# A change to a kernel

A Trainium2 kernel in Tile for eight cores. Each change is traced through the code before it is run; then its result is given, and at the end why.

## The reference

~~~python
import math
import jax, jax.numpy as jnp
from jax import lax
import numpy as np
D_MODEL = 1024
BATCH = 1
SEQ = 256
DEPTH = 2
D_MIX = D_MODEL
DIFF_HEADS = 4
DIFF_QK_DIM = D_MIX // 16
DIFF_V_DIM = 2 * DIFF_QK_DIM
RET_HEADS = 4
RET_K_DIM = D_MIX // 16
RET_V_DIM = D_MIX // 8
D_FF = ((8 * D_MODEL // 3 + 255) // 256) * 256
Q_BLOCK = 128
RET_CHUNK = 128
NORM_EPS = 1e-6
HALF_STEP = 0.5
LAMBDA_INIT_STD = 0.1
DIFF_QK_W = DIFF_HEADS * 2 * DIFF_QK_DIM
DIFF_V_W = DIFF_HEADS * DIFF_V_DIM
RET_QK_W = RET_HEADS * RET_K_DIM
RET_V_W = RET_HEADS * RET_V_DIM
IN_COLS = 2 * DIFF_QK_W + DIFF_V_W + 2 * RET_QK_W + 2 * RET_V_W
OUT_ROWS = DIFF_V_W + RET_V_W
kernel_name = 'hymba_diffattn_retention_macaron'
def rmsnorm(x, g):
    xf = x.astype(jnp.float32)
    y = xf * lax.rsqrt(jnp.mean(xf * xf, axis=-1, keepdims=True) + NORM_EPS)
    return (y * g.astype(jnp.float32)).astype(x.dtype)
def head_rms(x):
    return x * lax.rsqrt(jnp.mean(x * x, axis=-1, keepdims=True) + NORM_EPS)
def swiglu(x, w_gate, w_up, w_down):
    return (jax.nn.silu(x @ w_gate) * (x @ w_up)) @ w_down
def alibi_slopes(n_heads):
    return jnp.asarray(2.0 ** (-8.0 * np.arange(1, n_heads + 1) / n_heads), dtype=jnp.float32)
def retention_log_decay(n_heads):
    return jnp.asarray(np.log(1.0 - 2.0 ** (-5.0 - np.arange(n_heads))), dtype=jnp.float32)
def diff_heads(t, B, S):
    return jnp.transpose(t.reshape(B, S, DIFF_HEADS, 2, DIFF_QK_DIM), (0, 2, 3, 1, 4))
def diff_attention(q, k, v, lam, lam_init, subln_g):
    B, H, _, S, d = q.shape
    dv = v.shape[-1]
    nb = S // Q_BLOCK
    scale = d ** -0.5
    slopes = alibi_slopes(H)
    key_pos = jnp.arange(S)
    q_blocks = jnp.moveaxis(q.reshape(B, H, 2, nb, Q_BLOCK, d), 3, 0)
    g = subln_g.astype(jnp.float32)
    def block(args):
        idx, qb = args
        q_pos = idx * Q_BLOCK + jnp.arange(Q_BLOCK)
        dist = (q_pos[:, None] - key_pos[None, :]).astype(jnp.float32)
        bias = -slopes[:, None, None] * dist
        s = jnp.einsum('bhcqd,bhckd->bhcqk', qb, k).astype(jnp.float32) * scale + bias[None, :, None]
        s = jnp.where(dist >= 0, s, -jnp.inf)
        p = jax.nn.softmax(s, axis=-1)
        probs = p[:, :, 0] - lam * p[:, :, 1]
        o = jnp.einsum('bhqk,bhkv->bhqv', probs.astype(v.dtype), v).astype(jnp.float32)
        return head_rms(o) * g * (1.0 - lam_init)
    out = lax.map(block, (jnp.arange(nb), q_blocks))
    return jnp.transpose(out, (1, 0, 3, 2, 4)).reshape(B, S, H * dv)
def retention(q, k, v):
    B, S, H, dk = q.shape
    dv = v.shape[-1]
    C = RET_CHUNK
    N = S // C
    lg = retention_log_decay(H)
    q = q.reshape(B, N, C, H, dk)
    k = k.reshape(B, N, C, H, dk) * (dk ** -0.5)
    v = v.reshape(B, N, C, H, dv)
    pos = jnp.arange(C, dtype=jnp.float32)
    rel = pos[:, None] - pos[None, :]
    intra = jnp.where(rel >= 0, jnp.exp(lg[:, None, None] * rel), 0.0)
    scores = jnp.einsum('bnihd,bnjhd->bnhij', q, k) * intra
    inner = jnp.einsum('bnhij,bnjhv->bnihv', scores, v)
    tail = jnp.exp(lg[:, None] * (C - 1.0 - pos))
    kv = jnp.einsum('bnjhd,bnjhv,hj->nbhdv', k, v, tail)
    chunk_decay = jnp.exp(lg * C)[None, :, None, None]
    def step(state, kv_n):
        return state * chunk_decay + kv_n, state
    _, prev = lax.scan(step, jnp.zeros(kv.shape[1:], kv.dtype), kv)
    head = jnp.exp(lg[:, None] * (pos + 1.0))
    cross = jnp.einsum('bnihd,nbhdv,hi->bnihv', q, prev, head)
    o = (inner + cross).astype(jnp.float32)
    return head_rms(o).reshape(B, S, H * dv)
def setup_float32(seed: int = 0) -> dict:
    key = jax.random.key(0)
    ks = jax.random.split(key, 20)
    f32 = jnp.float32
    def normal(k, shape, scale):
        return jax.random.normal(k, shape, f32) * scale
    def gain(k, shape):
        return 1.0 + 0.02 * jax.random.normal(k, shape, f32)
    return {
        'x': normal(ks[0], (BATCH, SEQ, D_MODEL), 1.0),
        'norm_ffn1': gain(ks[1], (DEPTH, D_MODEL)),
        'w1_gate': normal(ks[2], (DEPTH, D_MODEL, D_FF), D_MODEL ** -0.5),
        'w1_up': normal(ks[3], (DEPTH, D_MODEL, D_FF), D_MODEL ** -0.5),
        'w1_down': normal(ks[4], (DEPTH, D_FF, D_MODEL), D_FF ** -0.5),
        'norm_mix': gain(ks[5], (DEPTH, D_MODEL)),
        'w_in': normal(ks[6], (DEPTH, D_MODEL, IN_COLS), D_MODEL ** -0.5),
        'lambda_q1': normal(ks[7], (DEPTH, DIFF_QK_DIM), LAMBDA_INIT_STD),
        'lambda_k1': normal(ks[8], (DEPTH, DIFF_QK_DIM), LAMBDA_INIT_STD),
        'lambda_q2': normal(ks[9], (DEPTH, DIFF_QK_DIM), LAMBDA_INIT_STD),
        'lambda_k2': normal(ks[10], (DEPTH, DIFF_QK_DIM), LAMBDA_INIT_STD),
        'diff_subln': gain(ks[11], (DEPTH, DIFF_V_DIM)),
        'w_out': normal(ks[12], (DEPTH, OUT_ROWS, D_MODEL), OUT_ROWS ** -0.5),
        'norm_ffn2': gain(ks[13], (DEPTH, D_MODEL)),
        'w2_gate': normal(ks[14], (DEPTH, D_MODEL, D_FF), D_MODEL ** -0.5),
        'w2_up': normal(ks[15], (DEPTH, D_MODEL, D_FF), D_MODEL ** -0.5),
        'w2_down': normal(ks[16], (DEPTH, D_FF, D_MODEL), D_FF ** -0.5),
        'norm_final': gain(ks[17], (D_MODEL,)),
    }
def reference_float32(x, norm_ffn1, w1_gate, w1_up, w1_down, norm_mix, w_in, lambda_q1, lambda_k1, lambda_q2, lambda_k2, diff_subln, w_out, norm_ffn2, w2_gate, w2_up, w2_down, norm_final):
    B, S, _ = x.shape
    split_at = np.cumsum([DIFF_QK_W, DIFF_QK_W, DIFF_V_W, RET_QK_W, RET_QK_W, RET_V_W]).tolist()
    for l in range(DEPTH):
        x = x + HALF_STEP * swiglu(rmsnorm(x, norm_ffn1[l]), w1_gate[l], w1_up[l], w1_down[l])
        h = rmsnorm(x, norm_mix[l])
        proj = h @ w_in[l]
        dq, dk, dv, rq, rk, rv, rg = jnp.split(proj, split_at, axis=-1)
        lam_init = 0.8 - 0.6 * math.exp(-0.3 * l)
        lam = (jnp.exp(jnp.sum(lambda_q1[l].astype(jnp.float32) * lambda_k1[l].astype(jnp.float32)))
               - jnp.exp(jnp.sum(lambda_q2[l].astype(jnp.float32) * lambda_k2[l].astype(jnp.float32)))
               + lam_init)
        v_heads = jnp.transpose(dv.reshape(B, S, DIFF_HEADS, DIFF_V_DIM), (0, 2, 1, 3))
        o_diff = diff_attention(diff_heads(dq, B, S), diff_heads(dk, B, S), v_heads, lam, lam_init, diff_subln[l])
        o_ret = retention(rq.reshape(B, S, RET_HEADS, RET_K_DIM),
                          rk.reshape(B, S, RET_HEADS, RET_K_DIM),
                          rv.reshape(B, S, RET_HEADS, RET_V_DIM))
        o_ret = jax.nn.silu(rg.astype(jnp.float32)) * o_ret
        mixed = jnp.concatenate([o_diff, o_ret], axis=-1).astype(x.dtype)
        x = x + mixed @ w_out[l]
        x = x + HALF_STEP * swiglu(rmsnorm(x, norm_ffn2[l]), w2_gate[l], w2_up[l], w2_down[l])
    return rmsnorm(x, norm_final)
_drawn_inputs = setup_float32
def setup_float32(seed=0):
    import zlib
    import numpy as np
    out = dict(_drawn_inputs(seed))
    spreads = {}
    factors = {'norm_ffn1': 3.58,
     'lambda_q2': 4.459,
     'diff_subln': 13.26,
     'norm_ffn2': 5.569,
     'norm_final': 8.251}
    for name, (base, spread) in spreads.items():
        noise = np.random.default_rng([zlib.crc32(name.encode()), seed]).standard_normal(out[name].shape)
        drawn = base * np.exp(spread * noise) if base else spread * noise
        out[name] = __import__('jax').numpy.asarray(drawn.astype(out[name].dtype))
    for name, factor in factors.items():
        out[name] = (out[name] * factor).astype(out[name].dtype)
    return out
def setup_inputs():
    return {k: jnp.asarray(v).astype(jnp.bfloat16) for k, v in setup_float32(0).items()}
def reference(**inputs):
    out = reference_float32(**{k: v.astype(jnp.float32) for k, v in inputs.items()})
    return jax.tree.map(lambda v: v.astype(jnp.bfloat16), out)
~~~

## The kernel

This version passes the check below.

~~~python
import math
import ml_dtypes
import numpy as np
import concourse.bass as bass
from concourse import mybir
from contextlib import ExitStack
ACT = mybir.ActivationFunctionType
ALU = mybir.AluOpType
AX = mybir.AxisListType
BF = mybir.dt.bfloat16
F32 = mybir.dt.float32
I32 = mybir.dt.int32
I16 = mybir.dt.int16
P = 128
D = 1024
KT = 8
FS = 352
FCH = ((0, 128), (128, 128), (256, 96))
DEPTH = 2
EPS = 1e-6
GROUPS = [list(range(8))]
ALL8 = ("core_a", "core_b", "hbm")
BANKS = 6
def input_shard_spec():
    return {
        "w1_gate": (None, None, ALL8),
        "w1_up": (None, None, ALL8),
        "w1_down": (None, ALL8, None),
        "w2_gate": (None, None, ALL8),
        "w2_up": (None, None, ALL8),
        "w2_down": (None, ALL8, None),
        "w_out": (None, ALL8, None),
        "norm_mix": (None, ALL8),
        "norm_ffn2": (None, ALL8),
        "norm_final": (ALL8,),
    }
def _tables():
    i = np.arange(P)[:, None].astype(np.float64)
    j = np.arange(P)[None, :].astype(np.float64)
    mb = np.zeros((8, P, 2 * P), np.float32)
    ft = np.zeros((8, P, 2 * P + 8), np.float32)
    for c in range(8):
        h = c % 4
        if c < 4:
            slope = 2.0 ** (-8.0 * (h + 1) / 4)
            mb[c, :, :P] = -slope * (P + i - j)
            mb[c, :, P:] = np.where(i >= j, -slope * (i - j), -1e30)
            ft[c, :, 2 * P + 1] = 1.0
            ft[c, :, 2 * P + 2] = -1.0
            for l in range(DEPTH):
                ft[c, :, 2 * P + 3 + l] = 1.0 - (0.8 - 0.6 * math.exp(-0.3 * l))
        else:
            lg = np.float64(np.float32(np.log(1.0 - 2.0 ** (-5.0 - h))))
            mb[c, :, P:] = np.where(i >= j, 0.0, -1e30)
            ft[c, :, :P] = np.exp(lg * (P + j - i))
            ft[c, :, P : 2 * P] = np.where(j >= i, np.exp(lg * np.maximum(j - i, 0)), 0.0)
            ft[c, :, 2 * P] = 1.0
    return mb.astype(ml_dtypes.bfloat16), ft
class Op:
    __slots__ = ("eng", "dur", "reads", "writes", "fn", "ready", "lat", "deps", "users", "psum", "start", "end", "cp", "idx", "prio")
LAT = {"PE": 200, "DVE": 130, "ACT": 150, "POOL": 0}
class Plan:
    def __init__(self):
        self.ops = []
        self.writers = {}
        self.prio = 0
        self.psum_of = {}
    def op(self, eng, dur, reads, writes, fn, ready=0, psum=()):
        o = Op()
        o.eng, o.dur, o.fn, o.ready = eng, dur, fn, ready
        o.idx = len(self.ops)
        o.prio = self.prio
        o.deps = set()
        for k in reads:
            assert k in self.writers, k
            o.deps.update(self.writers[k])
        for k in writes:
            self.writers.setdefault(k, []).append(o)
        o.psum = [k for k in psum]
        o.users = []
        o.reads, o.writes = reads, writes
        o.lat = LAT.get(eng, 0)
        for k in (*reads, *writes):
            if k.startswith("p:"):
                self.psum_of.setdefault(k, []).append(o)
        for d in o.deps:
            d.users.append(o)
        self.ops.append(o)
        return o
    def schedule(self):
        for o in reversed(self.ops):
            o.cp = o.dur + max([u.cp + o.lat for u in o.users], default=0)
        done = []
        pending = list(self.ops)
        ndep = {o: len(o.deps) for o in pending}
        ready = [o for o in pending if not ndep[o]]
        free = {}
        live = {}
        started = set()
        while ready:
            best = None
            for o in ready:
                t = max([o.ready, free.get(o.eng, 0)] + [d.end + (d.lat if d.eng != o.eng or o.eng != "PE" else 0) for d in o.deps])
                new = [k for k in o.psum if k not in live]
                if new:
                    held = [k for k in live if k in self.psum_of]
                    ends = []
                    for k in held:
                        us = self.psum_of[k]
                        ends.append(max(u.end for u in us) + 150 if all(u in started for u in us) else float("inf"))
                    ends.sort()
                    over = len([e for e in ends if e > t]) + len(new) - BANKS
                    if over > 0:
                        e = [e for e in ends if e > t][over - 1]
                        if e == float("inf"):
                            continue
                        t = e
                key = (t + 60 * o.prio, -o.cp)
                if best is None or key < best[0]:
                    best = (key, t, o)
            assert best is not None, "no PSUM bank"
            _, t, o = best
            ready.remove(o)
            for k in o.psum:
                live.setdefault(k, True)
            for k in [k for k in live if all(u in started and u.end <= t for u in self.psum_of[k])]:
                del live[k]
            for k in o.psum:
                live.setdefault(k, True)
            o.start, o.end = t, t + o.dur
            free[o.eng] = o.end
            started.add(o)
            done.append(o)
            for u in o.users:
                ndep[u] -= 1
                if not ndep[u]:
                    ready.append(u)
        assert len(done) == len(self.ops)
        done.sort(key=lambda o: (o.start, o.idx))
        return done
def mm_ns(n):
    return n / 2.4 + 3
def dve_ns(n):
    return 62 + 1.04 * n
def act_ns(n, ptr=0):
    return 55 + 0.833 * n + 93 * ptr
XCHG = 1250
def kernel(tc, ins, outs):
    nc = tc.nc
    x, out = ins["x"], outs[0]
    mb_np, ft_np = _tables()
    mb_d = nc.inline_tensor(mb_np, name="score_bias_tab")
    ft_d = nc.inline_tensor(ft_np, name="decay_flag_tab")
    id_d = nc.inline_tensor(np.eye(P).astype(ml_dtypes.bfloat16), name="ident_bf_tab")
    idf_d = nc.inline_tensor(np.eye(P).astype(np.float32), name="ident_f_tab")
    with ExitStack() as es:
        cst = es.enter_context(tc.sbuf_pool(name="cst", bufs=1))
        wp = es.enter_context(tc.sbuf_pool(name="wp", bufs=1))
        xc = es.enter_context(tc.sbuf_pool(name="xc", bufs=1))
        wk = es.enter_context(tc.sbuf_pool(name="wk", bufs=1))
        pacc = es.enter_context(tc.psum_pool(name="pacc", bufs=1))
        ps = es.enter_context(tc.psum_pool(name="ps", bufs=BANKS))
        xrow = [xc.tile([P, D], BF, name=f"xrow{h}") for h in range(2)]
        ident = cst.tile([P, P], BF, name="ident")
        identf = cst.tile([P, P], F32, name="identf")
        gl = cst.tile([13, P], BF, name="gl")
        mb = cst.tile([P, 2 * P], BF, name="mb")
        ft = cst.tile([P, 2 * P + 8], F32, name="ft")
        xcol = [xc.tile([P, P], BF, name=f"xcol{h}") for h in range(2)]
        row1 = cst.tile([1, 7 * 128], BF, name="row1")
        why = "a function of the core index, in 0..7"
        def within(v, lo, hi):
            return nc.s_assert_within(v, lo, hi, skip_runtime_bounds_check_because=why)
        WGU = {}
        WDN = {}
        WIN = {}
        WOUT = {}
        def load_ffn(l, which, step, engs):
            g, u, d = (ins[f"w{which}_{s}"] for s in ("gate", "up", "down"))
            wt = wp.tile([P, KT, 2, FS], BF, name=f"wgu{which}{l}")
            wd = wp.tile([P, 3, D], BF, name=f"wdn{which}{l}")
            n = 0
            for s, w in enumerate((g, u)):
                for k in range(0, KT, step):
                    engs[n % len(engs)].dma_start(out=wt[:, k : k + step, s, :], in_=w[l].rearrange("(k p) f -> p k f", p=P)[:, k : k + step, :])
                    n += 1
            for c, (f0, fn) in enumerate(FCH):
                for q in range(0, D, 512):
                    engs[0].dma_start(out=wd[:fn, c, q : q + 512], in_=d[l, f0 : f0 + fn, q : q + 512])
            WGU[which, l], WDN[which, l] = wt, wd
        def load_mix(l, step):
            wt = wp.tile([P, KT, 4, P], BF, name=f"win{l}")
            wo = wp.tile([P, D], BF, name=f"wo{l}")
            src = ins["w_in"][l].rearrange("(k p) f -> p k f", p=P)
            for n, o in enumerate((oq, ok, ov, og)):
                for k in range(0, KT, step):
                    nc.sync.dma_start(out=wt[:, k : k + step, n, :], in_=src[:, k : k + step, bass.ds(o, P)])
            for q in range(0, D, 512):
                nc.sync.dma_start(out=wo[:, q : q + 512], in_=ins["w_out"][l, :, q : q + 512])
            WIN[l], WOUT[l] = wt, wo
        with tc.manual_schedule(engines={mybir.EngineType.SP}):
            nc.scalar.preload_act_table_set("exp_and_others")
            nc.scalar.dma_start(out=ident[:], in_=id_d[:, :])
            nc.scalar.dma_start(out=gl[0:8, :], in_=ins["norm_ffn1"][0].rearrange("(k p) -> k p", p=P))
            for h in range(2):
                nc.sync.dma_start(out=xrow[h][:], in_=x[0, h * P : (h + 1) * P, :])
            load_ffn(0, 1, 2, (nc.sync, nc.scalar))
            pid = within(nc.sync.partition_id(), 0, 7)
            ret = within(nc.sync.snap(pid >> 2), 0, 1)
            loc = within(nc.sync.snap(pid & 3), 0, 3)
            oq_ = nc.sync.snap(ret * 1536 + loc * 128 - ret * loc * 64)
            oq = within(oq_, 0, 1728)
            ok = within(nc.sync.snap(oq_ + 512 - ret * 256), 256, 1984)
            ov = within(nc.sync.snap(pid * 128 + 1024 + ret * 512), 1024, 2432)
            og = within(nc.sync.snap(pid * 128 + 2048), 2048, 2944)
            for h in range(2):
                nc.sync.dma_start(out=xcol[h][:], in_=x[0, h * P : (h + 1) * P, bass.ds(pid * P, P)])
            nc.sync.dma_start(out=gl[8:9, :], in_=ins["norm_ffn1"][1:2, bass.ds(pid * P, P)])
            nc.sync.dma_start(out=gl[9:11, :], in_=ins["norm_mix"][:, :])
            nc.sync.dma_start(out=gl[11:13, :], in_=ins["norm_ffn2"][:, :])
            load_mix(0, 4)
            nc.sync.dma_start(out=mb[:], in_=mb_d[bass.ds(pid, 1)].rearrange("a p f -> (a p) f"))
            nc.sync.dma_start(out=ft[:], in_=ft_d[bass.ds(pid, 1)].rearrange("a p f -> (a p) f"))
            for n, nm in enumerate(("lambda_q1", "lambda_k1", "lambda_q2", "lambda_k2")):
                nc.sync.dma_start(out=row1[:, n * 128 : n * 128 + 128], in_=ins[nm].rearrange("(o l) d -> o (l d)", o=1))
            nc.sync.dma_start(out=row1[:, 512:768], in_=ins["diff_subln"].rearrange("(o l) d -> o (l d)", o=1))
            nc.sync.dma_start(out=row1[:, 768:896], in_=ins["norm_final"].rearrange("(o d) -> o d", o=1))
            nc.sync.dma_start(out=identf[:], in_=idf_d[:, :])
            load_ffn(0, 2, 1, (nc.sync,))
            load_ffn(1, 1, 1, (nc.sync,))
            load_mix(1, 2)
            load_ffn(1, 2, 1, (nc.sync,))
        a2a_out = {}
        ag_out = {}
        for b in range(6):
            for h in range(2):
                a2a_out[b, h] = xc.tile([P, 8, P], BF, name=f"a2o{b}{h}")
                ag_out[b, h] = xc.tile([P, 8, P + 2], I16, name=f"ago{b}{h}")
        shared = [t[:] for t in a2a_out.values()] + [t[:] for t in ag_out.values()]
        plan = Plan()
        op = plan.op
        T = {}
        def sb(name, shape, dt=F32, tag=None):
            if name not in T:
                T[name] = wk.tile(list(shape), dt, name=(tag or name).replace(":", "_"), tag=tag or name)
            return T[name]
        def pt(name, shape):
            if name not in T:
                T[name] = ps.tile(list(shape), F32, name="bank", tag="bank")
            return T[name]
        racc = [pacc.tile([P, P], F32, name=f"racc{h}") for h in range(2)]
        V, S, T_ = nc.vector, nc.scalar, nc.tensor
        def flat(ap):
            return ap.rearrange("p a b -> p (a b)")
        with tc.collective(replica_groups=GROUPS, shared_outs=shared, sems=24) as cc:
            sem_it = iter(cc.sems)
            def send(src_key, dst_key, dst, src, **kw):
                def fn():
                    s = next(sem_it)
                    inc = cc.remote_dma_broadcast_einops(dst, src(), remote_sem=s, **kw)
                    cc.wait_inc(s, inc, acquire=[dst])
                o = op("POOL", 40, [src_key], ["sent:" + dst_key], fn)
                op("WIRE", 740, ["sent:" + dst_key], [dst_key], lambda: None).lat = 750
            def newton(n, h, m_key, m, want):
                y0, y1 = (lambda: sb(f"y0{n}{h}", [P, 1])), (lambda: sb(f"y1{n}{h}", [P, 1]))
                t0, t1 = (lambda: sb(f"t0{n}{h}", [P, 1])), (lambda: sb(f"t1{n}{h}", [P, 1]))
                k = m_key + ":n"
                op("DVE", 69, [m_key], [k + "0"], lambda: V.tensor_scalar(
                    out=y0()[:].bitcast(I32), in0=m().bitcast(I32), scalar1=-0.5, scalar2=float(0x5F3759DF), op0=ALU.mult, op1=ALU.add))
                op("DVE", 69, [k + "0"], [k + "1"], lambda: V.scalar_tensor_tensor(
                    out=t0()[:], in0=y0()[:], scalar=m(), in1=y0()[:], op0=ALU.mult, op1=ALU.mult))
                op("DVE", 69, [k + "1"], [k + "2"], lambda: V.tensor_scalar(
                    out=t0()[:], in0=t0()[:], scalar1=-0.5, scalar2=1.5, op0=ALU.mult, op1=ALU.add))
                op("DVE", 69, [k + "2"], [k + "3"], lambda: V.tensor_mul(y1()[:], y0()[:], t0()[:]))
                op("DVE", 69, [k + "3"], [k + "4"], lambda: V.scalar_tensor_tensor(
                    out=t1()[:], in0=y1()[:], scalar=m(), in1=y1()[:], op0=ALU.mult, op1=ALU.mult))
                op("DVE", 69, [k + "4"], [k + "5"], lambda: V.tensor_scalar(
                    out=t1()[:], in0=t1()[:], scalar1=-0.5, scalar2=1.5, op0=ALU.mult, op1=ALU.add))
                for key, f in want:
                    op("DVE", 69, [k + "5"], [key], lambda key=key, f=f: V.scalar_tensor_tensor(
                        out=sb(key, [P, 1], tag=key.split("@")[0])[:], in0=y1()[:], scalar=f, in1=t1()[:], op0=ALU.mult, op1=ALU.mult))
            def c_tile(name, shape, dt=F32):
                T[name] = cst.tile(list(shape), dt, name=name)
                return T[name]
            ones1 = c_tile("ones1", [P, 1], BF)
            onesr = c_tile("onesr", [1, P], BF)
            onesf = c_tile("onesf", [1, P])
            gcol = c_tile("gcol", [P, 13])
            def f():
                V.memset(ones1[:], 1.0)
                V.memset(onesr[:], 1.0)
                V.memset(onesf[:], 1.0)
            op("DVE", 200, [], ["ones"], f)
            op("PE", 100, [], ["p:gp0"], lambda: T_.matmul(pt("p:gp0", [P, 8])[:], lhsT=gl[0:8, :], rhs=ident[:8, :8], start=True, stop=True),
               ready=2300, psum=["p:gp0"])
            op("DVE", 80, ["p:gp0"], ["gcol0"], lambda: V.tensor_copy(gcol[:, 0:8], T["p:gp0"][:]))
            op("PE", 100, [], ["p:gp1"], lambda: T_.matmul(pt("p:gp1", [P, 13])[:], lhsT=gl[:], rhs=ident[:13, :13], start=True, stop=True),
               ready=9000, psum=["p:gp1"])
            op("DVE", 80, ["p:gp1"], ["gcol"], lambda: V.tensor_copy(gcol[:, 8:13], T["p:gp1"][:, 8:13]))
            pr = c_tile("pr", [1, 2, 128])
            ls = c_tile("ls", [1, 4])
            le = c_tile("le", [P, 4])
            lam = c_tile("lam", [P, 2])
            gvb = [c_tile(f"gvb{l}", [P, P]) for l in range(2)]
            cf = [c_tile(f"cf{l}", [P, 2]) for l in range(2)]
            gfb = c_tile("gfb", [P, P])
            def f():
                V.tensor_mul(pr[:, 0, :], row1[:, 0:128], row1[:, 128:256])
                V.tensor_mul(pr[:, 1, :], row1[:, 256:384], row1[:, 384:512])
                V.tensor_reduce(out=ls[:], in_=pr[:].rearrange("p a (l d) -> p (a l) d", d=64), axis=AX.X, op=ALU.add)
            op("DVE", 900, [], ["ls"], f, ready=15500)
            op("PE", 100, ["ls", "ones"], ["p:lp"], lambda: T_.matmul(pt("p:lp", [P, 4])[:], lhsT=onesf[:], rhs=ls[:], start=True, stop=True), psum=["p:lp"])
            op("ACT", 80, ["p:lp"], ["le"], lambda: S.activation(le[:], T["p:lp"][:], ACT.Exp))
            op("PE", 200, ["ones"], ["p:bp"], lambda: T_.matmul(pt("p:bp", [P, 384])[:], lhsT=onesr[:], rhs=row1[:, 512:896], start=True, stop=True),
               ready=15500, psum=["p:bp"])
            def f():
                V.tensor_sub(lam[:], le[:, 0:2], le[:, 2:4])
                for l in range(2):
                    V.tensor_copy(cf[l][:, 0:1], ft[:, 257:258])
                    V.tensor_scalar(out=cf[l][:, 1:2], in0=lam[:, l : l + 1], scalar1=0.8 - 0.6 * math.exp(-0.3 * l),
                                    scalar2=ft[:, 258:259], op0=ALU.add, op1=ALU.mult)
            op("DVE", 600, ["le"], ["cf"], f)
            for l in range(2):
                op("DVE", 200, ["p:bp"], ["gvb"], lambda l=l: V.tensor_scalar(
                    out=gvb[l][:], in0=T["p:bp"][:, l * P : (l + 1) * P], scalar1=ft[:, 259 + l : 260 + l], scalar2=None, op0=ALU.mult))
            op("DVE", 200, ["p:bp"], ["gfb"], lambda: V.tensor_copy(gfb[:], T["p:bp"][:, 256:384]))
            def xslice(b, h, k):
                if b == 0:
                    return T[f"xT0{h}"][:, k, :]
                return ag_out[b - 1, h][:, k, 0:P].bitcast(BF)
            def first(h):
                for k in range(KT):
                    pk = f"p:x{k}{h}"
                    op("PE", 110, [], [pk], lambda k=k, pk=pk: T_.matmul(
                        pt(pk, [P, P])[:], lhsT=xrow[h][:, k * P : (k + 1) * P], rhs=ident[:], start=True, stop=True),
                       ready=2900 + 700 * h, psum=[pk])
                    dst = lambda k=k: sb(f"xT0{h}", [P, KT, P], BF)[:, k, :]
                    if k % 2:
                        op("ACT", act_ns(P, 1), [pk, "gcol0"], [f"in0{h}"], lambda k=k, pk=pk, dst=dst: S.activation(
                            dst(), T[pk][:], ACT.Copy, scale=gcol[:, k : k + 1]))
                    else:
                        op("DVE", dve_ns(P), [pk, "gcol0"], [f"in0{h}"], lambda k=k, pk=pk, dst=dst: V.tensor_scalar(
                            out=dst(), in0=T[pk][:], scalar1=gcol[:, k : k + 1], scalar2=None, op0=ALU.mult))
                op("ACT", 1000, [], [f"ss0{h}"], lambda: S.activation(
                    sb(f"junk{h}", [P, D], BF)[:], xrow[h][:], ACT.Square, scale=1.0 / 32, accum_out=sb(f"ss0{h}", [P, 1])[:]), ready=2900 + 700 * h)
                op("DVE", 69, [f"ss0{h}"], [f"m0{h}"], lambda: V.tensor_scalar(
                    out=sb(f"m{h}", [P, 1])[:], in0=sb(f"ss0{h}", [P, 1])[:], scalar1=EPS, scalar2=None, op0=ALU.add))
                op("PE", 110, [], [f"acc{h}"], lambda: T_.matmul(racc[h][:], lhsT=xcol[h][:], rhs=ident[:], start=True, stop=True), ready=8500)
            def mean_sq(b, h):
                op("DVE", 75, [f"in{b}{h}"], [f"m{b}{h}"], lambda: V.tensor_reduce(
                    out=sb(f"m{h}", [P, 1])[:], in_=flat(ag_out[b - 1, h][:, :, P : P + 2].bitcast(F32)), axis=AX.X, op=ALU.add))
            def emit_y(b, h, rs_key):
                y = lambda: sb(f"y{h}", [P, 8, P], BF)
                op("DVE", dve_ns(512), [f"p:y0{b}{h}", rs_key], [f"y{b}{h}"], lambda: V.tensor_scalar(
                    out=flat(y()[:])[:, 0:512], in0=T[f"p:y0{b}{h}"][:], scalar1=T[rs_key][:], scalar2=None, op0=ALU.mult))
                op("ACT", act_ns(512, 1), [f"p:y1{b}{h}", rs_key], [f"y{b}{h}"], lambda: S.activation(
                    flat(y()[:])[:, 512:1024], T[f"p:y1{b}{h}"][:], ACT.Copy, scale=T[rs_key][:]))
            def ffn(b, l, which, h, wready):
                wt, wd = WGU[which, l], WDN[which, l]
                u = f"{b}{h}"
                if b:
                    mean_sq(b, h)
                newton("x", h, f"m{u}", lambda: sb(f"m{h}", [P, 1])[:], [(f"rh{h}@{u}", 0.5)])
                rh = f"rh{h}@{u}"
                op("DVE", 69, [rh], [f"rq{h}@{u}"], lambda: V.tensor_mul(sb(f"rq{h}@{u}", [P, 1], tag=f"rq{h}")[:], T[rh][:], T[rh][:]))
                def mms(i, pk):
                    def fn():
                        t = pt(pk, [P, FS])
                        for k in range(KT):
                            T_.matmul(t[:], lhsT=xslice(b, h, k), rhs=wt[:, k, i, :], start=k == 0, stop=k == KT - 1)
                    return fn
                op("PE", 8 * mm_ns(FS), [f"in{u}"], [f"p:g{u}"], mms(0, f"p:g{u}"), psum=[f"p:g{u}"], ready=wready)
                op("PE", 8 * mm_ns(FS), [f"in{u}"], [f"p:u{u}"], mms(1, f"p:u{u}"), psum=[f"p:u{u}"], ready=wready + (1500 if wready else 0))
                th, tg, a, aT = (lambda: sb(f"th{h}", [P, FS])), (lambda: sb(f"tg{h}", [P, FS])), (lambda: sb(f"a{h}", [P, FS], BF)), (lambda: sb(f"aT{h}", [P, 3, P], BF))
                op("ACT", act_ns(FS, 1), [f"p:g{u}", rh], [f"th{u}"], lambda: S.activation(th()[:], T[f"p:g{u}"][:], ACT.Tanh, scale=T[rh][:]))
                op("DVE", dve_ns(FS), [f"p:g{u}", f"th{u}"], [f"tg{u}"], lambda: V.scalar_tensor_tensor(
                    out=tg()[:], in0=th()[:], scalar=1.0, in1=T[f"p:g{u}"][:], op0=ALU.add, op1=ALU.mult))
                for c, (f0, fn) in enumerate(FCH):
                    pk = f"p:aT{c}{u}"
                    op("DVE", dve_ns(fn), [f"tg{u}", f"p:u{u}"], [f"a{c}{u}"], lambda f0=f0, fn=fn: V.tensor_mul(
                        a()[:, f0 : f0 + fn], tg()[:, f0 : f0 + fn], T[f"p:u{u}"][:, f0 : f0 + fn]))
                    op("PE", mm_ns(P), [f"a{c}{u}"], [pk], lambda f0=f0, fn=fn, pk=pk: T_.matmul(
                        pt(pk, [P, P])[:fn, :], lhsT=a()[:, f0 : f0 + fn], rhs=ident[:], start=True, stop=True), psum=[pk])
                    op("ACT", act_ns(P), [pk], [f"aT{c}{u}"], lambda c=c, fn=fn, pk=pk: S.copy(aT()[:fn, c, :], T[pk][:fn, :]))
                for c, (f0, fn) in enumerate(FCH):
                    for n in range(2):
                        pk = f"p:y{n}{u}"
                        op("PE", mm_ns(512), [f"aT{c}{u}"], [pk], lambda c=c, fn=fn, n=n, pk=pk: T_.matmul(
                            pt(pk, [P, 512])[:], lhsT=aT()[:fn, c, :], rhs=wd[:fn, c, n * 512 : n * 512 + 512], start=c == 0, stop=c == 2), psum=[pk])
                emit_y(b, h, f"rq{h}@{u}")
            def exchange(b, h, gi):
                u = f"{b}{h}"
                send(f"y{u}", f"rec{u}", a2a_out[b, h][:], lambda: T[f"y{h}"][:], rearrange="R p S f -> S p R f")
                rec = a2a_out[b, h]
                def red():
                    for s in range(8):
                        T_.matmul(racc[h][:], lhsT=rec[:, s, :], rhs=ident[:], start=False, stop=s == 7, skip_group_check=True)
                op("PE", 8 * mm_ns(P), [f"rec{u}", f"acc{h}"], [f"acc{h}", f"accw{u}"], red)
                msg = lambda: sb(f"msg{h}", [P, P + 2], I16)
                op("ACT", act_ns(P), [f"accw{u}"], [f"xsq{u}"], lambda: S.activation(sb(f"xsq{h}", [P, P], BF)[:], racc[h][:], ACT.Square, scale=1.0 / 32))
                op("DVE", dve_ns(P), [f"accw{u}", "gcol"], [f"msg{u}"], lambda: V.tensor_scalar(
                    out=msg()[:, 0:P].bitcast(BF), in0=racc[h][:], scalar1=gcol[:, gi : gi + 1], scalar2=None, op0=ALU.mult))
                pk = f"p:ss{u}"
                op("PE", 60, [f"xsq{u}", "ones"], [pk], lambda: T_.matmul(
                    pt(pk, [P, 1])[:], lhsT=T[f"xsq{h}"][:], rhs=ones1[:], start=True, stop=True), psum=[pk])
                op("DVE", 69, [pk], [f"msg{u}"], lambda: V.tensor_scalar(
                    out=msg()[:, P : P + 2].bitcast(F32), in0=T[pk][:], scalar1=EPS / 8, scalar2=None, op0=ALU.add))
                send(f"msg{u}", f"in{b + 1}{h}", ag_out[b, h][:], lambda: T[f"msg{h}"][:], repeat="R p f -> S p R f")
            def mixer(b, l, h, wready):
                wt, wo = WIN[l], WOUT[l]
                u = f"{b}{h}"
                mean_sq(b, h)
                r8, r1, rh = f"r8{h}@{u}", f"r1{h}@{u}", f"rh{h}@{u}"
                newton("x", h, f"m{u}", lambda: sb(f"m{h}", [P, 1])[:], [(r8, 0.125), (r1, 1.0), (rh, 0.5)])
                op("DVE", 69, [rh], [f"rc{u}"], lambda: V.tensor_mul(sb(f"rc{h}", [P, 1])[:], T[rh][:], ft[:, 256:257]))
                def fn():
                    t = pt(f"p:q{u}", [P, 4, P])
                    for k in range(KT):
                        T_.matmul(flat(t[:]), lhsT=xslice(b, h, k), rhs=flat(wt[:, k]), start=k == 0, stop=k == KT - 1)
                op("PE", 8 * mm_ns(512), [f"in{u}"], [f"p:q{u}"], fn, psum=[f"p:q{u}"], ready=wready)
                q = lambda i: T[f"p:q{u}"][:, i, :]
                qs, ks, qT = (lambda: sb(f"qs{h}", [P, P], BF)), (lambda: sb(f"ks{h}", [P, P], BF)), (lambda: sb(f"qT{h}", [P, P], BF))
                kT, vv = (lambda: sb(f"kT{l}", [P, 2, P], BF)), (lambda: sb(f"vv{l}", [P, 2, P], BF))
                op("DVE", dve_ns(P), [f"p:q{u}", r8], [f"qs{u}"], lambda: V.tensor_scalar(out=qs()[:], in0=q(0), scalar1=T[r8][:], scalar2=None, op0=ALU.mult))
                op("ACT", act_ns(P, 1), [f"p:q{u}", r1], [f"ks{u}"], lambda: S.activation(ks()[:], q(1), ACT.Copy, scale=T[r1][:]))
                op("PE", mm_ns(P), [f"qs{u}"], [f"p:tq{u}"], lambda: T_.matmul(pt(f"p:tq{u}", [P, P])[:], lhsT=qs()[:], rhs=ident[:], start=True, stop=True), psum=[f"p:tq{u}"])
                op("DVE", dve_ns(P), [f"p:tq{u}"], [f"qT{u}"], lambda: V.tensor_copy(qT()[:], T[f"p:tq{u}"][:]))
                op("PE", mm_ns(P), [f"ks{u}"], [f"p:tk{u}"], lambda: T_.matmul(pt(f"p:tk{u}", [P, P])[:], lhsT=ks()[:], rhs=ident[:], start=True, stop=True), psum=[f"p:tk{u}"])
                op("ACT", act_ns(P), [f"p:tk{u}"], [f"kT{l}{h}"], lambda: S.copy(kT()[:, h, :], T[f"p:tk{u}"][:]))
                op("ACT", act_ns(P, 1), [f"p:q{u}", r1], [f"vv{l}{h}"], lambda: S.activation(vv()[:, h, :], q(2), ACT.Copy, scale=T[r1][:]))
                gth, gz, comb = (lambda: sb(f"gth{h}", [P, P])), (lambda: sb(f"gz{h}", [P, P])), (lambda: sb(f"comb{h}", [P, P]))
                op("ACT", act_ns(P, 1), [f"p:q{u}", rh], [f"gth{u}"], lambda: S.activation(gth()[:], q(3), ACT.Tanh, scale=T[rh][:]))
                op("DVE", dve_ns(P), [f"p:q{u}", f"gth{u}"], [f"gz{u}"], lambda: V.scalar_tensor_tensor(
                    out=gz()[:], in0=gth()[:], scalar=1.0, in1=q(3), op0=ALU.add, op1=ALU.mult))
                op("DVE", dve_ns(P), [f"gz{u}", f"rc{u}", "gvb"], [f"comb{u}"], lambda: V.scalar_tensor_tensor(
                    out=comb()[:], in0=gz()[:], scalar=T[f"rc{h}"][:], in1=gvb[l][:], op0=ALU.mult, op1=ALU.add))
                nk = h + 1
                kk = [f"kT{l}{i}" for i in range(nk)]
                vk = [f"vv{l}{i}" for i in range(nk)]
                for c in range(2):
                    sp = f"p:s{c}{u}"
                    op("PE", mm_ns(nk * P), [f"p:q{u}"], [sp], lambda sp=sp: T_.matmul(
                        pt(sp, [P, nk * P])[:], lhsT=ident[:], rhs=mb[:, (2 - nk) * P :], start=True, stop=False), psum=[sp], ready=wready)
                    op("PE", mm_ns(nk * P), [f"qT{u}", *kk, sp], [sp + "f"], lambda c=c, sp=sp: T_.matmul(
                        T[sp][:], lhsT=qT()[c * 64 : c * 64 + 64, :], rhs=flat(kT()[c * 64 : c * 64 + 64, 0:nk]), start=False, stop=True))
                    op("DVE", dve_ns(nk * P), [sp, sp + "f"], [f"nm{c}{u}"], lambda c=c, sp=sp: V.tensor_reduce(
                        out=sb(f"nm{c}{h}", [P, 1])[:], in_=T[sp][:], axis=AX.X, op=ALU.max, negate=True))
                    op("ACT", act_ns(nk * P, 2), [sp, f"nm{c}{u}"], [f"e{c}{u}"], lambda c=c, sp=sp: S.activation(
                        flat(sb(f"e{c}{h}", [P, nk, P], BF)[:]), T[sp][:], ACT.Exp, bias=T[f"nm{c}{h}"][:], accum_out=sb(f"se{c}{h}", [P, 1])[:]))
                    op("DVE", 69, [f"e{c}{u}"], [f"rc{c}{u}"], lambda c=c: V.reciprocal(sb(f"rs{c}{h}", [P, 1])[:], T[f"se{c}{h}"][:]))
                    op("DVE", 190, [f"rc{c}{u}", "cf"], [f"dg{c}{u}"], lambda c=c: V.tensor_scalar(
                        out=sb(f"dg{c}{h}", [P, P], BF)[:], in0=ident[:], scalar1=T[f"rs{c}{h}"][:], scalar2=cf[l][:, c : c + 1], op0=ALU.mult, op1=ALU.mult))
                rp = f"p:rt{u}"
                op("PE", nk * mm_ns(P), [f"qT{u}", *kk], [rp], lambda: [T_.matmul(
                    pt(rp, [P, nk, P])[:, kb, :], lhsT=kT()[0:64, kb, :], rhs=qT()[0:64, :], start=True, stop=True) for kb in range(nk)], psum=[rp])
                op("DVE", dve_ns(nk * P), [rp], [f"rt{u}"], lambda: V.tensor_mul(
                    flat(sb(f"rt{h}", [P, nk, P])[:]), flat(T[rp][:]), ft[:, (1 - h) * P : 2 * P]))
                pp = f"p:pp{u}"
                def fn():
                    t = pt(pp, [P, nk, P])
                    for kb in range(nk):
                        for c in range(2):
                            T_.matmul(t[:, kb, :], lhsT=T[f"e{c}{h}"][:, kb, :], rhs=T[f"dg{c}{h}"][:], start=c == 0, stop=c == 1)
                op("PE", 2 * nk * mm_ns(P), [f"e0{u}", f"e1{u}", f"dg0{u}", f"dg1{u}"], [pp], fn, psum=[pp])
                op("DVE", dve_ns(nk * P), [pp, f"rt{u}"], [f"pT{u}"], lambda: V.tensor_add(
                    flat(sb(f"pT{h}", [P, nk, P], BF)[:]), flat(T[pp][:]), flat(T[f"rt{h}"][:])))
                po = f"p:o{u}"
                op("PE", nk * mm_ns(P), [f"pT{u}", *vk], [po], lambda: [T_.matmul(
                    pt(po, [P, P])[:], lhsT=T[f"pT{h}"][:, kb, :], rhs=vv()[:, kb, :], start=kb == 0, stop=kb == nk - 1) for kb in range(nk)], psum=[po])
                op("DVE", dve_ns(P), [po, f"comb{u}"], [f"og{u}"], lambda: V.tensor_mul(sb(f"og{h}", [P, P], BF)[:], T[po][:], T[f"comb{h}"][:]))
                op("ACT", act_ns(P) + 100, [po], [f"oss{u}"], lambda: S.activation(
                    sb(f"osq{h}", [P, P])[:], T[po][:], ACT.Square, scale=P ** -0.5, accum_out=sb(f"oss{h}", [P, 1])[:]))
                op("DVE", 69, [f"oss{u}"], [f"mo{u}"], lambda: V.tensor_scalar(
                    out=sb(f"mo{h}", [P, 1])[:], in0=T[f"oss{h}"][:], scalar1=EPS, scalar2=None, op0=ALU.add))
                newton("o", h, f"mo{u}", lambda: sb(f"mo{h}", [P, 1])[:], [(f"ro{h}@{u}", 1.0)])
                to = f"p:to{u}"
                op("PE", mm_ns(P), [f"og{u}"], [to], lambda: T_.matmul(pt(to, [P, P])[:], lhsT=T[f"og{h}"][:], rhs=ident[:], start=True, stop=True), psum=[to])
                op("ACT", act_ns(P), [to], [f"oT{u}"], lambda: S.copy(sb(f"oT{h}", [P, P], BF)[:], T[to][:]))
                for n in range(2):
                    pk = f"p:y{n}{u}"
                    op("PE", mm_ns(512), [f"oT{u}"], [pk], lambda n=n, pk=pk: T_.matmul(
                        pt(pk, [P, 512])[:], lhsT=T[f"oT{h}"][:], rhs=wo[:, n * 512 : n * 512 + 512], start=True, stop=True), psum=[pk])
                emit_y(b, h, f"ro{h}@{u}")
            def last(b, h):
                u = f"{b}{h}"
                send(f"y{u}", f"rec{u}", a2a_out[b, h][:], lambda: T[f"y{h}"][:], rearrange="R p S f -> S p R f")
                rec = a2a_out[b, h]
                op("DVE", dve_ns(P), [f"acc{h}"], [f"xf{h}"], lambda: V.tensor_copy(sb(f"xf{h}", [P, P])[:], racc[h][:]))
                pk = f"p:f{h}"
                op("PE", 220, [f"xf{h}"], [pk], lambda: T_.matmul(pt(pk, [P, P])[:], lhsT=T[f"xf{h}"][:], rhs=identf[:], start=True, stop=False), psum=[pk])
                op("PE", 8 * mm_ns(P), [f"rec{u}", pk], [pk + "f"], lambda: [T_.matmul(
                    T[pk][:], lhsT=ident[:], rhs=rec[:, s, :], start=False, stop=s == 7) for s in range(8)])
                msg = lambda: sb(f"msg{h}", [P, P + 2], I16)
                op("DVE", dve_ns(P), [pk, pk + "f", "gfb"], [f"msg{u}"], lambda: V.tensor_mul(msg()[:, 0:P].bitcast(BF), T[pk][:], gfb[:]))
                op("ACT", act_ns(P) + 100, [pk, pk + "f"], [f"fss{h}"], lambda: S.activation(
                    sb(f"fsq{h}", [P, P])[:], T[pk][:], ACT.Square, scale=1.0 / 32, accum_out=sb(f"fss{h}", [P, 1])[:]))
                op("DVE", 69, [f"fss{h}"], [f"msg{u}"], lambda: V.tensor_scalar(
                    out=msg()[:, P : P + 2].bitcast(F32), in0=T[f"fss{h}"][:], scalar1=EPS / 8, scalar2=None, op0=ALU.add))
                send(f"msg{u}", f"in6{h}", ag_out[b, h][:], lambda: T[f"msg{h}"][:], repeat="R p f -> S p R f")
                mean_sq(6, h)
                newton("x", h, f"m6{h}", lambda: sb(f"m{h}", [P, 1])[:], [(f"rf{h}@6", 1.0)])
                fr = ag_out[b, h]
                o = lambda: sb(f"o{h}", [P, 8, P], BF)
                dst = out[0, h * P : (h + 1) * P, :].rearrange("p (a b) -> p a b", a=8)
                op("ACT", act_ns(512, 1), [f"rf{h}@6"], [f"oa{h}"], lambda: S.activation(o()[:, 0:4], fr[:, 0:4, 0:P].bitcast(BF), ACT.Copy, scale=T[f"rf{h}@6"][:]))
                op("DVE", dve_ns(256), [f"rf{h}@6"], [f"ob{h}"], lambda: V.tensor_scalar(
                    out=o()[:, 4:8], in0=fr[:, 4:8, 0:P].bitcast(BF), scalar1=T[f"rf{h}@6"][:], scalar2=None, op0=ALU.mult))
                op("SP", 400, [f"oa{h}", f"ob{h}"], [f"out{h}"], lambda: nc.sync.dma_start(out=dst, in_=o()[:]))
            W0 = 5500
            blocks = [
                lambda h: (ffn(0, 0, 1, h, W0), exchange(0, h, 9)),
                lambda h: (mixer(1, 0, h, 15500), exchange(1, h, 11)),
                lambda h: (ffn(2, 0, 2, h, 0), exchange(2, h, 8)),
                lambda h: (ffn(3, 1, 1, h, 0), exchange(3, h, 10)),
                lambda h: (mixer(4, 1, h, 0), exchange(4, h, 12)),
                lambda h: (ffn(5, 1, 2, h, 0), last(5, h)),
            ]
            for h in range(2):
                plan.prio = h
                first(h)
            for b, f in enumerate(blocks):
                for h in range(2):
                    plan.prio = 2 * b + h
                    f(h)
            order = plan.schedule()
            print("PLAN", order[-1].end, [(o.writes[0], round(o.start)) for o in order if o.eng == "POOL"])
            with tc.manual_schedule():
                for o in order:
                    o.fn()
~~~

## The check

Each version is built for the chip and then run in the instruction-level simulator with its race detector on. The run must end, and the outputs must be finite and agree with the reference within bounds. A version can fail by a data race, a semaphore race, a deadlock, NaN or inf, wrong values, a read of memory that it has not written, or a refusal by the build. The simulator fills memory that was never written with NaN and refuses most reads of bytes that still belong to an earlier tile. Tile gives a tile its slot at its first write; tiles of one tag take their slots in the order in which the code first writes them, while other ready work may be reordered; a deadlock over slots is found when the kernel is built.

## Change 1, to the kernel above

~~~diff
--- before.py
+++ after.py
@@ -248,7 +248,10 @@
             if name not in T:
                 T[name] = ps.tile(list(shape), F32, name="bank", tag="bank")
             return T[name]
-        racc = [pacc.tile([P, P], F32, name=f"racc{h}") for h in range(2)]
+        racc_t = pacc.tile([P, 2, P], F32, name="racc")
+        racc = [racc_t[:, h, :] for h in range(2)]
+        warm_ps = pacc.tile([P, 512], F32, name="warm_ps")
+        warm_sb = cst.tile([P, 512], BF, name="warm_sb")
         V, S, T_ = nc.vector, nc.scalar, nc.tensor
         def flat(ap):
             return ap.rearrange("p a b -> p (a b)")
@@ -345,7 +348,7 @@
                     sb(f"junk{h}", [P, D], BF)[:], xrow[h][:], ACT.Square, scale=1.0 / 32, accum_out=sb(f"ss0{h}", [P, 1])[:]), ready=2900 + 700 * h)
                 op("DVE", 69, [f"ss0{h}"], [f"m0{h}"], lambda: V.tensor_scalar(
                     out=sb(f"m{h}", [P, 1])[:], in0=sb(f"ss0{h}", [P, 1])[:], scalar1=EPS, scalar2=None, op0=ALU.add))
-                op("PE", 110, [], [f"acc{h}"], lambda: T_.matmul(racc[h][:], lhsT=xcol[h][:], rhs=ident[:], start=True, stop=True), ready=8500)
+                op("PE", 110, [], [f"acc{h}"], lambda: T_.matmul(racc[h], lhsT=xcol[h][:], rhs=ident[:], start=True, stop=True), ready=8500)
             def mean_sq(b, h):
                 op("DVE", 75, [f"in{b}{h}"], [f"m{b}{h}"], lambda: V.tensor_reduce(
                     out=sb(f"m{h}", [P, 1])[:], in_=flat(ag_out[b - 1, h][:, :, P : P + 2].bitcast(F32)), axis=AX.X, op=ALU.add))
@@ -394,12 +397,12 @@
                 rec = a2a_out[b, h]
                 def red():
                     for s in range(8):
-                        T_.matmul(racc[h][:], lhsT=rec[:, s, :], rhs=ident[:], start=False, stop=s == 7, skip_group_check=True)
+                        T_.matmul(racc[h], lhsT=rec[:, s, :], rhs=ident[:], start=False, stop=s == 7, skip_group_check=True)
                 op("PE", 8 * mm_ns(P), [f"rec{u}", f"acc{h}"], [f"acc{h}", f"accw{u}"], red)
                 msg = lambda: sb(f"msg{h}", [P, P + 2], I16)
-                op("ACT", act_ns(P), [f"accw{u}"], [f"xsq{u}"], lambda: S.activation(sb(f"xsq{h}", [P, P], BF)[:], racc[h][:], ACT.Square, scale=1.0 / 32))
+                op("ACT", act_ns(P), [f"accw{u}"], [f"xsq{u}"], lambda: S.activation(sb(f"xsq{h}", [P, P], BF)[:], racc[h], ACT.Square, scale=1.0 / 32))
                 op("DVE", dve_ns(P), [f"accw{u}", "gcol"], [f"msg{u}"], lambda: V.tensor_scalar(
-                    out=msg()[:, 0:P].bitcast(BF), in0=racc[h][:], scalar1=gcol[:, gi : gi + 1], scalar2=None, op0=ALU.mult))
+                    out=msg()[:, 0:P].bitcast(BF), in0=racc[h], scalar1=gcol[:, gi : gi + 1], scalar2=None, op0=ALU.mult))
                 pk = f"p:ss{u}"
                 op("PE", 60, [f"xsq{u}", "ones"], [pk], lambda: T_.matmul(
                     pt(pk, [P, 1])[:], lhsT=T[f"xsq{h}"][:], rhs=ones1[:], start=True, stop=True), psum=[pk])
@@ -485,7 +488,7 @@
                 u = f"{b}{h}"
                 send(f"y{u}", f"rec{u}", a2a_out[b, h][:], lambda: T[f"y{h}"][:], rearrange="R p S f -> S p R f")
                 rec = a2a_out[b, h]
-                op("DVE", dve_ns(P), [f"acc{h}"], [f"xf{h}"], lambda: V.tensor_copy(sb(f"xf{h}", [P, P])[:], racc[h][:]))
+                op("DVE", dve_ns(P), [f"acc{h}"], [f"xf{h}"], lambda: V.tensor_copy(sb(f"xf{h}", [P, P])[:], racc[h]))
                 pk = f"p:f{h}"
                 op("PE", 220, [f"xf{h}"], [pk], lambda: T_.matmul(pt(pk, [P, P])[:], lhsT=T[f"xf{h}"][:], rhs=identf[:], start=True, stop=False), psum=[pk])
                 op("PE", 8 * mm_ns(P), [f"rec{u}", pk], [pk + "f"], lambda: [T_.matmul(
@@ -524,6 +527,20 @@
                     f(h)
             order = plan.schedule()
             print("PLAN", order[-1].end, [(o.writes[0], round(o.start)) for o in order if o.eng == "POOL"])
+            def keep_warm(ns):
+                n = int(ns * 2.4)
+                while n >= 128:
+                    w = min(n, 512)
+                    T_.matmul(warm_ps[:, :w], lhsT=warm_sb[:, 0:P], rhs=warm_sb[:, :w], start=True, stop=True)
+                    n -= w
+            pe = [o for o in order if o.eng == "PE"]
+            gap = {}
+            for o, n in zip(pe, pe[1:]):
+                gap[o] = 0.8 * (n.start - o.end) - 60
             with tc.manual_schedule():
+                V.memset(warm_sb[:], 0.0)
+                keep_warm(pe[0].start - 700)
                 for o in order:
                     o.fn()
+                    if gap.get(o, 0) > 0:
+                        keep_warm(gap[o])
~~~

### Trace

1. The hunks in order.
 - Hunk 1 replaces two PSUM tiles `racc0` and `racc1` (one bank each in `pacc`) by one tile `racc_t` of `[P, 2, P]` F32, with `racc[h] = racc_t[:, h, :]`. It adds `warm_ps` `[P, 512]` F32 in `pacc` and `warm_sb` `[P, 512]` BF in `cst`.
 - Hunk 2 changes the start matmul of `acc{h}` to write `racc[h]`, now an access pattern.
 - Hunk 3 changes the eight reduction matmuls, the ACT Square and the DVE scale in `exchange` likewise.
 - Hunk 4 changes the copy to `xf{h}` in `last` likewise.
 - Hunk 5 adds `keep_warm`, a `gap` table over the PE ops, a memset of `warm_sb`, and dummy matmuls into `warm_ps`.

2. PSUM space. `racc_t` takes 2*128*4 = 1024 bytes per partition and is padded to one 2 KiB bank. `warm_ps` takes 512*4 = 2048 bytes, one bank. `ps` keeps `BANKS = 6`. The sum is 8 banks, as before, so PSUM fits. `warm_sb` adds 1024 bytes per partition of SBUF; growth is small.

3. Operand forms. `racc_t[:, h, :]` has shape `[P, P]`, partitions in dim 0, unit step along the free dim. It starts at byte 0 for h=0 and byte 512 for h=1, both multiples of 4. The matmul outputs are 128 F32 columns within one bank. ACT and DVE read it as their single PSUM tensor input. The dropped `[:]` on each use leaves the same region. No operand turns illegal.

4. The warm matmuls. Who writes `warm_sb` before its first read? `V.memset(warm_sb[:], 0.0)` is emitted before the first `keep_warm`, covering all 512 columns, and Tile makes the PE read depend on it. The output `warm_ps[:, :w]` has `w` between 128 and 512, within one bank, and every matmul has `start=True, stop=True`. Nothing reads `warm_ps`, and zeros times zeros are finite. First trip: `pe[0]` is the `p:gp0` matmul or another op at ready 2300, so `keep_warm(1600)` gives n = 3840, which is seven matmuls of 512 and one of 256, then n = 0 ends the loop. A gap below 54 ns gives n < 128 and no matmul. The last PE op has no `gap` entry and `gap.get(o, 0)` returns 0. These matmuls wait only on the memset and follow one another on PE, so they add no cycle. They close clean.

5. Could the shared bank make a bank collision? PE may write columns 128..255 in `red` for h=1 while DVE or ACT reads columns 0..127 for h=0. Both lie in one tile, and Tile's bank tracker serialises two engines on one bank within a tensor. The emission order is the list from `plan.schedule()`, so each added dependency points backwards in that list. No race and no cycle follows from this; it costs time only.

6. The accumulation state of the shared bank. The group for half h opens with `T_.matmul(racc[h], lhsT=xcol[h][:], rhs=ident[:], start=True, stop=True)` and is continued by `T_.matmul(racc[h], ..., start=False, stop=s == 7, skip_group_check=True)`. The question is whether the opening of one half disturbs the other half. The Trainium skill, under PSUM, states that a `first_mm` matmul clears the written bits, not the data, over the whole 2 KiB bank on the quadrants it writes, and that a later matmul without it overwrites where the bit is clear. Both openings write 128 partitions, hence all four quadrants.

7. By hand, taking the order acc0, then acc1. Both have `ready=8500`, no plan dependencies, and differ in `prio` by 1.
 - acc0: clears the bank's bits, writes x rows 0..127 of this core's columns into columns 0..127, and sets bits 0..127.
 - acc1: clears all 512 columns' bits, bits 0..127 included, writes columns 128..255, and sets bits 128..255. The data in columns 0..127 remains, its bits clear.
 - `red` for b=0, h=0, s=0: `start=False` with bits 0..127 clear, so it overwrites the residual x with `rec[:, 0, :]` and sets the bits. Trips s=1..7 add. The result is the sum of the eight FFN partials without x.
 - `red` for b=0, h=1: bits 128..255 are set, so x + sum is right.
 - Later `red` calls (b=1..4) add correctly for both halves onto what is there. No further `start=True` touches this bank.

8. Does some other order rescue it? If acc1 is issued before acc0, half 1 loses x the same way. If acc1 were issued after `red` of b=0, h=0, it would clear bits 0..127 over x + sum, and the next `red` for h=0 (b=1) would overwrite all of that. Every order has two starts in one bank with a later `start=False` accumulation into the half opened first. In the previous code each half had its own bank, so the clear could not reach the other half. Tile's ordering concerns engines and does not preserve the bits.

9. Is the loss caught earlier as a refusal? The openings carry `stop=True`, so each is a closed group when the other starts, and the reductions carry `skip_group_check=True`. The printed lines thus give a group check nothing to object to. The skill says of the chip that such a loss raises no error, and the simulator follows the written bits.

10. Is the deviation large, and is it finite? Overwritten data is finite `rec` data, and every column was written, so no NaN arises. `x` has unit scale. After block 0 rows 0..127 hold only 0.5 times the FFN output instead of x plus it. The gain of `norm_ffn1` is near 3.58, so the FFN term is of order a few units and the missing residual is a considerable share. The error passes through the mixer, through the keys and values that rows 128..255 read, and through all later blocks to the final norm. Such a change of the residual is far above bf16 rounding.

11. The other new same-bank case, `p:rt` with several starts in one bank, is untouched; each of its matmuls is complete on its own and nothing accumulates afterwards.

12. Weighing. Space, operands, warm matmuls, collisions and cycles close. The shared zero region of `racc_t` loses one half's residual on every schedule, with finite data and no error. The forecast is finite but wrong outputs.

Verdict before the run: it gives wrong values (chance of passing: 3 in 100).

### Result

The version gave wrong values.

~~~text
AssertionError: relative error 3.440720e-01 > 2e-2
assert 0.34407198637670294 < 0.02
~~~

## Trying a fix

Steps 6 to 8 found this: the relative error 3.440720e-01 against 2e-2 fits the loss of one half's residual. A repair needs a single bank clear before both `acc{h}` writes; one zero matmul over `racc_t` supplies it whichever half comes first.

~~~diff
--- before.py
+++ after.py
@@ -349,5 +349,5 @@
                 op("DVE", 69, [f"ss0{h}"], [f"m0{h}"], lambda: V.tensor_scalar(
                     out=sb(f"m{h}", [P, 1])[:], in0=sb(f"ss0{h}", [P, 1])[:], scalar1=EPS, scalar2=None, op0=ALU.add))
-                op("PE", 110, [], [f"acc{h}"], lambda: T_.matmul(racc[h], lhsT=xcol[h][:], rhs=ident[:], start=True, stop=True), ready=8500)
+                op("PE", 110, [], [f"acc{h}"], lambda: T_.matmul(racc[h], lhsT=xcol[h][:], rhs=ident[:], start=False, stop=True, skip_group_check=True), ready=8500)
             def mean_sq(b, h):
                 op("DVE", 75, [f"in{b}{h}"], [f"m{b}{h}"], lambda: V.tensor_reduce(
@@ -540,4 +540,5 @@
             with tc.manual_schedule():
                 V.memset(warm_sb[:], 0.0)
+                T_.matmul(flat(racc_t[:]), lhsT=warm_sb[:, 0:P], rhs=warm_sb[:, 0 : 2 * P], start=True, stop=True)
                 keep_warm(pe[0].start - 700)
                 for o in order:
~~~

The zero matmul is emitted before every planned op, writes 0.0 to all 256 columns and sets their bits. Both openings and all reductions then add, and no later start touches that bank. It reads only columns the memset wrote and needs no new space. The openings take the `skip_group_check=True` that `red` already carries, since they continue a closed group. The remaining risk is a second fault hidden by the large error; the warm matmuls already built and ran, so it weighs little. Chance of passing: 93 in 100.

The patched version passed the check.

The run confirms that one clear before both openings cures the fault in the simulator; the patched version was not run on a chip. The shared bank, `warm_ps` and the warm matmuls all stay, and nothing of the change is given up. The zero matmul adds one wait on the memset of `warm_sb`, which the warm matmuls behind it already need. The word "needs" before the patch is too strong: `start=True` kept only on the opening issued first would also leave the other half's bits clear and then let both halves accumulate. Both hunks were tested together, and `skip_group_check=True` on the openings was not tested alone.

## Why change 1 failed

The rule that decides the case is on the Trainium skill's PSUM page: `first_mm` clears the written bits, not the data, of the whole 2 KiB bank on each quadrant written, and a later matmul without it overwrites where a bit is clear. Before the change `racc0` and `racc1` each had a bank, so neither opening could reach the other's bits. A chip would be harmed too: the page reports this loss as measured on trn2, without an error raised.

The trace in hindsight. The forecast was right, and steps 6 and 7 decided it. Recounted: 1024 bytes for `racc_t`, 8 banks, n = 3840 as seven matmuls of 512 and one of 256 (given a first PE op at 2300); all hold. Three side remarks are false, none of them deciding. Step 4's limit of 54 ns is 53.3, from 128 / 2.4: a value of 53.5 still gives one matmul. Step 8's "Every order", repeated as "every schedule" in step 12, is too wide: an opening of half 1 issued after the fifth reduction of half 0 would cost nothing, since `last` only copies `racc[0]`; `ready=8500` and the low `prio` keep the scheduler from that order. Step 11 calls `p:rt` a new same-bank case, but it stands in the kernel before the change. Step 7 leaves out that the reduction writes the transpose of `rec[:, 0, :]`, which is the `lhsT` against `ident`; the loss of x is the same. Step 9 rested on a group check whose code is not printed; the run reached the comparison, which settles that neither the build nor the simulator refused the version. Which half was opened first is likely h=0, from the lower `prio`, but no printed output shows it. The patched version keeps the shared bank, the warm matmuls and the memset, so the closures of steps 2 to 5 stand in the simulator.

To carry over. When separate PSUM accumulators are merged into one bank, list every `start=True` matmul into that bank in issue order, for each 32-partition quadrant, and check that none follows another group's opening there while that group still has `start=False` matmuls to come.
